# A change to a kernel

A Trainium2 kernel in Tile. Each change is traced through the code before it is run; then its result is given, and at the end why.

## The inputs

From the reference program:

~~~python
D_MODEL = 1024
BATCH = 1
SEQ = 256
DEPTH = 2
GRID_W = 64
CTX_LEN = 256
EPS = 1e-6
HA = 4
DKA = 128
DVA = 128
CONV_K = 3
CHUNK_A = 64
HB = 4
DKB = 64
DVB = 128
GATE_RANK = 16
GATE_NORM = 16.0
CHUNK_B = 16
HC = 4
DKC = 64
DVC = 128
Q_BLOCK = 128
ROPE_THETA = 10000.0
D_FF = 2816
N_EXPERTS = 8
TOP_K = 2
N_DENSE = (DEPTH + 1) // 2
N_MOE = DEPTH // 2
CONV_CH = 2 * HA * DKA + HA * DVA
IN_SIZES = (HA * DKA, HA * DKA, HA * DVA, HA * DVA, 2 * HA, 2 * HA,
            HB * DKB, HB * DKB, HB * DVB, HB * DVB, 2 * GATE_RANK,
            2 * HC * DKC, 2 * HC * DKC, HC * DVC,
            3 * D_MODEL)
IN_COLS = sum(IN_SIZES)
kernel_name = 'hybrid_deltanet_gla_diffattn_moe_dit'
_drawn_inputs = setup_inputs
def setup_inputs(seed: int = 0) -> dict:
    key = jax.random.key(seed)
    ks = iter(jax.random.split(key, 40))
    f32 = jnp.float32
    def nrm(shape, scale):
        return jax.random.normal(next(ks), shape, f32) * scale
    def gain(shape):
        return 1.0 + nrm(shape, 0.02)
    dt = jnp.exp(jax.random.uniform(next(ks), (DEPTH, 2, HA), f32, math.log(1e-3), math.log(1e-1)))
    return {
        'x': nrm((BATCH, SEQ, D_MODEL), 1.0),
        'c': nrm((BATCH, D_MODEL), 1.0),
        'ctx': nrm((BATCH, CTX_LEN, D_MODEL), 1.0),
        'c_ctx': nrm((D_MODEL,), 1.0),
        'w_mod': nrm((DEPTH, D_MODEL, 6 * D_MODEL), 0.5 * D_MODEL ** -0.5),
        'b_mod': nrm((DEPTH, 6 * D_MODEL), 0.01),
        'norm1_g': gain((DEPTH, D_MODEL)),
        'norm2_g': gain((DEPTH, D_MODEL)),
        'w_in': nrm((DEPTH, D_MODEL, IN_COLS), D_MODEL ** -0.5),
        'conv_a': nrm((DEPTH, CONV_K, CONV_CH), CONV_K ** -0.5),
        'a_log': jnp.log(jax.random.uniform(next(ks), (DEPTH, 2, HA), f32, 1.0, 16.0)),
        'dt_bias': dt + jnp.log(-jnp.expm1(-dt)),
        'gn_a': gain((DEPTH, DVA)),
        'w_gate2': nrm((DEPTH, 2, GATE_RANK, HB * DKB), GATE_RANK ** -0.5),
        'b_gate': nrm((DEPTH, 2, HB * DKB), 0.1),
        'gn_b': gain((DEPTH, DVB)),
        'lam_c': nrm((DEPTH, 4, DKC), 0.1),
        'gn_c': gain((DEPTH, DVC)),
        'w_o_a': nrm((DEPTH, HA * DVA, D_MODEL), (HA * DVA) ** -0.5),
        'w_o_b': nrm((DEPTH, HB * DVB, D_MODEL), (HB * DVB) ** -0.5),
        'w_o_c': nrm((DEPTH, HC * DVC, D_MODEL), (HC * DVC) ** -0.5),
        'w_out': nrm((DEPTH, D_MODEL, D_MODEL), D_MODEL ** -0.5),
        'ffn_w1': nrm((N_DENSE, D_MODEL, D_FF), D_MODEL ** -0.5),
        'ffn_w3': nrm((N_DENSE, D_MODEL, D_FF), D_MODEL ** -0.5),
        'ffn_w2': nrm((N_DENSE, D_FF, D_MODEL), D_FF ** -0.5),
        'router_w': nrm((N_MOE, D_MODEL, N_EXPERTS), D_MODEL ** -0.5),
        'moe_w1': nrm((N_MOE, N_EXPERTS, D_MODEL, D_FF), D_MODEL ** -0.5),
        'moe_w3': nrm((N_MOE, N_EXPERTS, D_MODEL, D_FF), D_MODEL ** -0.5),
        'moe_w2': nrm((N_MOE, N_EXPERTS, D_FF, D_MODEL), D_FF ** -0.5),
        'final_g': gain((D_MODEL,)),
    }
def setup_inputs(seed=0):
    import zlib
    import numpy as np
    out = dict(_drawn_inputs(seed))
    spreads = {}
    factors = {'norm1_g': 4.164,
     'norm2_g': 8.078,
     'gn_a': 6.517,
     'b_gate': 3.369,
     'gn_b': 5.965,
     'gn_c': 47.56,
     'final_g': 8.472}
    for name, (base, spread) in spreads.items():
        noise = np.random.default_rng([zlib.crc32(name.encode()), seed]).standard_normal(out[name].shape)
        drawn = base * np.exp(spread * noise) if base else spread * noise
        out[name] = __import__('jax').numpy.asarray(drawn.astype(out[name].dtype))
    for name, factor in factors.items():
        out[name] = (out[name] * factor).astype(out[name].dtype)
    return out
~~~

## The kernel

This version passes the check below. Parts that the changes do not touch are left out, as marked.

~~~python
import math
from contextlib import ExitStack
import numpy as np
import concourse.bass as bass
import concourse.tile as tile
from concourse import mybir
F32 = mybir.dt.float32
F32R = mybir.dt.float32r
U8 = mybir.dt.uint8
I32 = mybir.dt.int32
AF = mybir.ActivationFunctionType
OP = mybir.AluOpType
AX = mybir.AxisListType
DM = 1024
NT = 512
EPS = 1e-6
LEVELS = (64, 32, 16, 8, 4, 2, 1)
N_CH, N_SM, N_SD = 14, 8, 4
MOE_RAW = (1, 0, 0, 1, 0, 0)
MOE_PART = (1, 1, 1, 0)
def _fm(a, k):
    return a.reshape(k, 128, a.shape[-1]).transpose(1, 0, 2)
def _rows(v):
    return np.broadcast_to(v.reshape(1, -1), (128, v.size))
PAR = {}
def _par_cols():
    o = 0
    sizes = [("cc", 16), ("fin", 8), ("rout", 64)]
    for l in range(2):
        sizes += [(f"bmod{l}", 48), (f"n1{l}", 8), (f"n2{l}", 8), (f"conv{l}", 36), (f"gna{l}", 1),
                  (f"gnb{l}", 1), (f"gnc{l}", 1), (f"alog{l}", 8), (f"dtb{l}", 8), (f"lam{l}", 4)]
    for n, s in sizes:
        PAR[n] = (o, o + s)
        o += s
    return o
PAR_W = _par_cols()
CST = {}
for _i, (_n, _s) in enumerate([("ident", 128), ("tri0", 128), ("tri1", 128), ("neg0", 128),
                               ("neg1", 128), ("perm", 128), ("iota", 128), ("cos", 256), ("sin", 256), ("e8", 8)]):
    _o = max([v[1] for v in CST.values()], default=0)
    CST[_n] = (_o, _o + _s)
CST_W = max(v[1] for v in CST.values())
def _constants():
    t = np.arange(128)[:, None]
    x = np.arange(128)[None, :]
    c = np.zeros((128, CST_W), np.float32)
    def put(n, v):
        a, b = CST[n]
        c[:v.shape[0], a:b] = v
# ... lines 50 to 84 left out
    w[1] = w[0][:, ::-1, ::-1]
    wl = w.transpose(2, 0, 1, 3).reshape(128, 2, 1152)
    dm = (np.arange(128) % 32 >= 16)
    mk = np.zeros((128, 2 * 7 * 64 + 4), np.float32)
    mk[:, :896] = m.transpose(2, 0, 1, 3).reshape(128, 896)
    mk[:, 896] = dm
    return c, np.ascontiguousarray(wl), mk
UNITS = ([(0, i) for i in range(2)] + [(512, i) for i in range(2)] + [(1024, i) for i in range(2)]
         + [(1536, i) for i in range(2)] + [(2064, 0), (2320, 0)] + [(3088, 0), (3088, 1)]
         + [(3632, 0), (3632, 1), (4144, 0), (4144, 1)] + [(2576, 0), (2576, 1)] + [(4656, 0), (4656, 1)]
         + [(5168 + 1024 * j, n) for n in range(4) for j in range(3)])
U_QA, U_KA, U_VA, U_ZA, U_QB, U_KB, U_RB, U_QC, U_KC, U_VB, U_VC, U_G = 0, 2, 4, 6, 8, 9, 10, 12, 14, 16, 18, 20
def _pack(i):
# ... lines 98 to 102 left out
    def put(n, v):
        p, q = PAR[n]
        par[:, p:q] = v.reshape(128, q - p)
# ... lines 106 to 120 left out
    a["bg"] = np.stack([_rows(i["b_gate"][l]) for l in range(2)])
    a["cst"], a["wl"], a["mk"] = _constants()
    w2 = np.zeros((32, 2, 2, 256), f)
    for l in range(2):
        for d in range(2):
            w2[d * 16:(d + 1) * 16, l, d] = i["w_gate2"][l, d]
    a["w2g"] = w2.reshape(32, 1024)
    a["wmod"] = np.ascontiguousarray(i["w_mod"].reshape(2, 8, 128, 24, 256).transpose(0, 3, 2, 1, 4)).reshape(2, 24, 128, 2048)
    win = np.empty((2, 32, 128, 8, 256), f)
# ... lines 130 to 156 left out
class Prog:
    def __init__(self, tc, I, out, es, dbg=None, stop=None):
        self.tc, self.nc, self.I, self.out, self.dbg, self.stop = tc, tc.nc, I, out, dbg, stop
        self.cp = es.enter_context(tc.tile_pool(name="cst", bufs=1))
        self.st = es.enter_context(tc.tile_pool(name="stream", bufs=1))
        self.wk = es.enter_context(tc.tile_pool(name="work", bufs=1))
        self.pp = es.enter_context(tc.tile_pool(name="psum", bufs=1, space=bass.MemoryType.PSUM))
    def ch(self, shape, name, dt=F32):
        return self.wk.tile([128] + shape, dt, name=name, tag="c", bufs=N_CH)
    def sm(self, shape, name, dt=F32):
        return self.wk.tile([128] + shape, dt, name=name, tag="s", bufs=N_SM)
    def sd(self, shape, name, dt=F32):
        return self.wk.tile([128] + shape, dt, name=name, tag="d", bufs=N_SD)
    def ti(self, shape, name, dt=F32):
        return self.wk.tile([128] + shape, dt, name=name, tag="t", bufs=9)
    def pm(self, shape=(512,), name="pm"):
        return self.pp.tile([128] + list(shape), F32, name=name, tag="mm", bufs=3)
    def pq(self, shape=(512,), name="pq"):
        return self.pp.tile([128] + list(shape), F32, name=name, tag="q", bufs=5)
    def con(self, shape, name, dt=F32):
        return self.cp.tile(shape, dt, name=name, bufs=1)
    def dump(self, name, ap):
        if self.dbg is not None and name in self.dbg:
            self.nc.sync.dma_start(self.dbg[name], ap)
    def load(self, src, shape, tag="raw"):
        n = shape[0]
        if tag == "raw":
            r = self.st.tile([128] + shape, F32, name="raw", tag="raw", bufs=2)
        else:
            r = self.ch(shape, "rawc")
        self.nc.sync.dma_start(r, src.rearrange("p (a b) -> p a b", a=n))
        return r
    def part(self, v):
        nc = self.nc
        h = self.st.tile(list(v.shape), F32R, name="whi", tag="hi", bufs=3)
        l = self.st.tile(list(v.shape), F32R, name="wlo", tag="lo", bufs=3)
        nc.scalar.copy(h, v)
        nc.vector.tensor_sub(l, v, h.bitcast(F32))
        return h, l
    def split(self, hi, lo, src, n_src=None):
        self.nc.scalar.copy(hi, src)
        self.nc.vector.tensor_sub(lo, src, hi.bitcast(F32))
    def mm3(self, p, wh, wl, ah, al, first, last):
        mm = self.nc.tensor.matmul
        mm(p, wh, ah, start=first, stop=False)
        mm(p, wh, al, start=False, stop=False)
        mm(p, wl, ah, start=False, stop=last)
    def setup(self):
        nc, I = self.nc, self.I
        par = self.con([128, PAR_W], "par")
        nc.sync.dma_start(par[:, :PAR["bmod1"][0]], I["par"][:, :PAR["bmod1"][0]])
        self.P = lambda n: par[:, PAR[n][0]:PAR[n][1]]
        cst = self.con([128, CST_W], "cstt")
        nc.sync.dma_start(cst, I["cst"])
        self.C = lambda n: cst[:, CST[n][0]:CST[n][1]]
        self.par = par
        ones = self.con([128, 128], "ones")
        nc.vector.memset(ones, 1.0)
        self.ones = ones
        cb = self.con([128, 4], "cb")
        for k, v in enumerate((EPS, math.log(128 ** -0.5), 1.0, 0.0)):
            nc.vector.memset(cb[:, k:k + 1], v)
        self.eps, self.lnq, self.one, self.zero = (cb[:, k:k + 1] for k in range(4))
        cs = self.con([128, 8, 2], "cs")
        nc.scalar.activation(cs, self.P("cc").rearrange("p (k c) -> p k c", c=2), AF.Silu)
        self.cs = cs
        self.exp_tables()
        self.mod = [self.con([128, 48, 2], f"mod{l}") for l in range(2)]
        self.A = {}
    def setup2(self):
        nc, I = self.nc, self.I
        nc.sync.dma_start(self.par[:, PAR["bmod1"][0]:], I["par"][:, PAR["bmod1"][0]:])
        mk = self.con([128, 900], "mk", U8)
        r = self.st.tile([128, 900], F32, name="raw", tag="raw", bufs=2)
        nc.sync.dma_start(r, I["mk"])
        nc.vector.tensor_copy(mk, r)
        self.mask = mk[:, :896].rearrange("p (d l i) -> p d l i", d=2, l=7)
        self.dmask = mk[:, 896:897]
        wl = self.con([128, 2, 1152], "wlr", F32R)
        for d in range(2):
            r = self.st.tile([128, 1152], F32, name="raw", tag="raw", bufs=2)
            nc.sync.dma_start(r, I["wl"][:, d])
            nc.scalar.copy(wl[:, d], r)
        self.wl = wl
        w2 = self.con([32, 1024], "w2t")
        nc.sync.dma_start(w2, I["w2g"])
        self.w2 = w2
        self.nlam = []
        for l in range(2):
            lam = self.P(f"lam{l}").rearrange("p (a b) -> p a b", a=2)
            t = self.ti([2], "lamt")
            nc.vector.tensor_mul(t, lam[:, :, 0], lam[:, :, 1])
            q = self.pq((2,))
            nc.tensor.matmul(q, self.ones, t, start=True, stop=True)
            s = self.ti([2], "lams")
            nc.scalar.activation(s, q, AF.Exp)
            nl = self.con([128, 1], f"nlam{l}")
            li = 0.8 - 0.6 * math.exp(-0.3 * l)
            nc.vector.tensor_sub(nl, s[:, 1:2], s[:, 0:1])
            nc.vector.tensor_scalar(nl, nl, -li, None, op0=OP.add)
            self.nlam.append(nl)
            g = self.con([128, 1], f"gnc{l}")
            nc.vector.tensor_scalar(g, self.P(f"gnc{l}"), 1.0 - li, None, op0=OP.mult)
            self.A["gnc", l] = g
    def mod_unit(self, l, u):
        nc = self.nc
        w = self.load(self.I["wmod"][l, u], [8, 256])
        p = self.pm()
        for k in range(8):
            nc.tensor.matmul(p[:2, :256], self.cs[:, k], w[:, k], start=k == 0, stop=k == 7)
        r = self.wk.tile([128, 256], F32, name="modr", tag="mr", bufs=2)
        nc.scalar.copy(r[:2], p[:2, :256])
        q = self.pm()
        for a in range(2):
            nc.tensor.transpose(q[:, 2 * a:2 * a + 2], r[:2, a * 128:(a + 1) * 128], self.C("ident")[:2, :2])
        b = self.P(f"bmod{l}")[:, 2 * u:2 * u + 2]
        nc.vector.tensor_add(self.mod[l][:, 2 * u:2 * u + 2, :], q[:, :4].rearrange("p (a b) -> p a b", a=2),
                             b[:, :, None].to_broadcast([128, 2, 2]))
    def mod_a(self, l, i):
        nc = self.nc
        a = self.con([128, 8, 2], f"A{l}{i}")
        s = (1 if i == 1 else 4) * 8
        nc.vector.scalar_tensor_tensor(a, self.mod[l][:, s:s + 8], 1.0,
                                       self.P(f"n{i}{l}")[:, :, None].to_broadcast([128, 8, 2]),
                                       op0=OP.add, op1=OP.mult)
        self.A[l, i] = a
    def exp_tables(self):
        self.tc.keep_in_program_order(self.nc.scalar.preload_act_table_set("natural_log_exp_and_others"))
    def sigmoid(self, dst, x):
        nc = self.nc
        nc.scalar.activation(dst, x, AF.Exp, scale=-1.0)
        nc.scalar.activation(dst, dst, AF.Ln, bias=self.one)
        nc.scalar.activation(dst, dst, AF.Exp, scale=-1.0)
    def rstd(self, ps, n, scale, bias=None):
        nc = self.nc
        t = self.sd([512], "rs")
        nc.scalar.activation(t[:, :n], ps, AF.Ln, bias=self.eps, scale=scale)
        nc.scalar.activation(t[:, :n], t[:, :n], AF.Exp, bias=self.zero if bias is None else bias, scale=-0.5)
        return t
    def norm_stats(self, x):
        nc = self.nc
        p = self.pq()
        for k in range(0, 8, 2):
            sq = self.sd([2, 256], "sq")
            nc.scalar.activation(sq, x[:, k:k + 2], AF.Square)
            for a in range(2):
                nc.tensor.matmul(p[:, :256], self.ones, sq[:, a], start=k + a == 0, stop=k + a == 7)
        return self.rstd(p[:, :256], 256, 1.0 / DM)
    def norm_mod(self, l, i, x, c0):
        nc = self.nc
        A = self.A[l, i]
        s = 0 if i == 1 else 24
        B = self.mod[l][:, s:s + 8]
        n = 512 - c0
        per = 2048 // n
        HH, HL = [], []
        for H, nm in ((HH, "hh"), (HL, "hl")):
            for j in range(8 // per):
                t = self.ch([per, n], nm, F32R)
                H += [t[:, k] for k in range(per)]
        for (a, b, m) in ((0, 256, 1), (256, 512, 0)):
# ... lines 318 to 331 left out
    def proj(self, l, u, H, c0=0, c1=512):
        hh, hl = H
        w = self.load(self.I["win"][l, u], [8, 256])
        for c in range(2):
            wh, wl = self.part(w[:, :, c * 128:(c + 1) * 128])
            p = self.pm()
            for k in range(8):
                self.mm3(p[:, :c1 - c0], wh[:, k], wl[:, k], hh[k][:, c0:c1], hl[k][:, c0:c1], k == 0, k == 7)
            yield p[:, :c1 - c0]
    def proj_tok(self, l, u, H, dst):
        nc = self.nc
        hh, hl = H
        for c in range(2):
            w = self.load(self.I["win"][l, u + c], [8, 256])
            ws = [self.part(w[:, 4 * j:4 * j + 4]) for j in range(2)]
            for t in range(4):
                p = self.pm()
                s = slice(t * 128, (t + 1) * 128)
                for k in range(8):
                    wh, wl = ws[k // 4]
                    self.mm3(p[:, :256], hh[k][:, s], hl[k][:, s], wh[:, k % 4], wl[:, k % 4], k == 0, k == 7)
                nc.scalar.copy(dst[:, t, c * 256:(c + 1) * 256], p[:, :256])
    def a_proj(self, l, H):
        nc = self.nc
        conv = self.P(f"conv{l}").rearrange("p (c k) -> p c k", k=3)
        T = {}
        for n, u0, c0 in (("k", U_KA, 0), ("v", U_VA, 0), ("q", U_QA, 256 * l)):
            nt = 512 - c0
            T[n] = self.ch([4, nt], n + "T")
            ct = {"q": 0, "k": 4, "v": 8}[n]
            for u in range(2):
                for c, p in enumerate(self.proj(l, u0 + u, H, c0)):
# ... lines 364 to 376 left out
                    if n != "v":
                        sq = self.sd([512], "sq")
                        nc.scalar.activation(sq[:, :nt], d, AF.Square)
                        ps = self.pq()
                        nc.tensor.matmul(ps[:, :nt], self.ones, sq[:, :nt], start=True, stop=True)
                        rs = self.rstd(ps[:, :nt], nt, 1.0, self.lnq if n == "q" else None)
                        nc.vector.tensor_mul(d, d, rs[:, :nt])
        self.T = T
    def small_proj(self, l, H):
        nc = self.nc
        hh, hl = H
        wh, wl = self.part(self.load(self.I["wsm"][l], [8, 48]))
        p = self.pm()
        for k in range(8):
            self.mm3(p[:48], wh[:, k], wl[:, k], hh[k], hl[k], k == 0, k == 7)
        smt = self.con([48, 512], "smt")
        nc.scalar.copy(smt, p[:48])
        self.glr = smt
        q = self.pq((4, 48))
        for t in range(4):
            nc.tensor.transpose(q[:, t], smt[:, t * 128:(t + 1) * 128], self.C("ident")[:48, :48])
        X = self.sm([4, 16], "X")
        nc.vector.tensor_scalar(X[:, :, 0:8], q[:, :, 32:40], -1.0, None, op0=OP.mult)
# ... lines 400 to 411 left out
        D = {n: self.con([128, 2, 4, 4], n) for n in ("beta", "gc", "negc", "bk", "egl")}
# ... lines 413 to 426 left out
    def a_rows(self, d, tt):
        R = self.pq((4, 128), "R")
        for h in range(4):
            self.nc.tensor.transpose(R[:, h], self.D["gc"][:, d, tt, h:h + 1].to_broadcast([128, 128]),
                                     self.C("ident"))
        return R
    def a_prep(self, l):
# ... lines 434 to 442 left out
        for tt in range(4):
# ... lines 444 to 448 left out
        for tt in range(4):
# ... lines 450 to 456 left out
            G = self.pq((4, 128), "G")
            for h in range(4):
                nc.tensor.matmul(G[:, h], T["k"][:, h, cs], T["k"][:, h, cs], start=True, stop=True)
            if out:
                QK = self.pq((4, 128), "QK")
                for h in range(4):
                    nc.tensor.matmul(QK[:, h], T["k"][:, h, cs], T["q"][:, h, qs], start=True, stop=True)
            for d in range(2):
                R = self.a_rows(d, tt)
                E = self.sm([4, 128], "E")
# ... lines 467 to 476 left out
    def a_inv(self, s):
        nc = self.nc
        U = s["U"]
# ... lines 480 to 515 left out
        Q = W1.rearrange("p a i j -> p (a i j)").rearrange("p (d m j) -> p d m j", d=2, m=16)
# ... lines 517 to 526 left out
        for size in (32, 64):
            nm = 512 // size
            for m0 in range(0, 16, nm):
                for d in range(2):
# ... lines 531 to 534 left out
                    V = self.sm([nm, size], "V")
                    rng = []
                    for pr in range(64 // size):
                        r0 = pr * 2 * size
                        lo, hi = slice(r0, r0 + size), slice(r0 + size, r0 + 2 * size)
                        J, K = (lo, hi) if d == 0 else (hi, lo)
# ... lines 541 to 545 left out
                    for J, K, qj in rng:
                        for n, m in enumerate(ms):
                            mm(x[J, n], V[K, n], U[d][K, m, K], start=True, stop=True)
                        nc.vector.tensor_scalar(U[d][J, mv, K], x[J], -1.0, None, op0=OP.mult)
                    if size == 32:
                        J, K, qj = rng[d]
                        y = self.pq((nm, size), "y")
                        for n, m in enumerate(ms):
                            mm(y[K, n], U[d][K, m, K], V[K, n], start=True, stop=True)
                        nc.scalar.activation(Q[K, d, mv, qj], y[K], AF.Copy, scale=-1.0)
    def a_scan(self, l, s):
        nc, D, T = self.nc, self.D, self.T
        t0 = 2 * l
        oT = self.ch([4, 512 - 256 * l], "oTa")
        mm = nc.tensor.matmul
        bc = lambda n, d, tt: D[n][:, d, tt][:, :, None].to_broadcast([128, 4, 128])
        S = [None, None]
        wT = {}
        order = [[0, 1, 2, 3], [1, 0, 3, 2]]
        def wt(i, d):
            tt = order[d][i]
            X = self.sm([4, 128], "Xs")
            nc.vector.tensor_mul(X, s["U"][d][:, 4 * tt:4 * tt + 4], bc("negc", d, tt))
            p = self.pq((4, 128), "w")
            for h in range(4):
                mm(p[:, h], s["k"][:, tt, h], X[:, h], start=True, stop=True)
            wT[d] = self.sm([4, 128], "wT")
            nc.scalar.copy(wT[d], p)
        for i in range(4):
            for d in range(2):
# ... lines 576 to 580 left out
                V = self.pq((4, 128), "V")
# ... lines 582 to 591 left out
                if out:
                    vn = self.sm([4, 128], "vn")
                    nc.vector.tensor_mul(vn, V, bc("beta", d, tt))
                    if i:
                        R = self.a_rows(d, tt)
# ... lines 597 to 604 left out
                    if i % 2 == 0:
                        nc.scalar.copy(oT[:, :, qs], o)
                    else:
                        nc.vector.tensor_add(oT[:, :, qs], oT[:, :, qs], o)
                if i < 3:
                    Sn = self.sm([4, 128], "S")
                    if not i:
                        nc.scalar.copy(Sn, sp)
                    else:
                        for h in range(4):
# ... lines 615 to 618 left out
    def head_out(self, l, oT, gn, H, u, name):
# ... lines 620 to 622 left out
        if l == 0:
            yh = self.ch([4, 512], "yh", F32R)
            yl = self.ch([4, 512], "yl", F32R)
        else:
            y = self.ch([2, 4, 256], "yhl", F32R)
            yh, yl = y[:, 0], y[:, 1]
        for h in range(4):
            o = oT[:, h]
            if u is not None and h % 2 == 0:
                pz = self.proj(l, u + h // 2, H, c0)
            sq = self.sd([512], "sq")
            nc.scalar.activation(sq[:, :n], o, AF.Square)
            ps = self.pm()
            nc.tensor.matmul(ps[:, :n], self.ones, sq[:, :n], start=True, stop=True)
            if u is None:
                rs = self.rstd(ps[:, :n], n, 1.0 / 128)
                nc.vector.scalar_tensor_tensor(o, o, gn, rs[:, :n], op0=OP.mult, op1=OP.mult)
            else:
                pv = next(pz)
                z = self.sd([512], "z")
                nc.scalar.activation(z[:, :n], pv, AF.Exp, scale=-1.0)
                nc.vector.scalar_tensor_tensor(o, o, gn, pv, op0=OP.mult, op1=OP.mult)
# ... lines 645 to 648 left out
                nc.vector.tensor_mul(o, o, z[:, :n])
            self.split(yh[:, h], yl[:, h], o)
        if self.dbg is not None and f"{name}{l}" in self.dbg:
            nc.sync.dma_start(self.dbg[f"{name}{l}"][:, :, c0:512], oT)
        return yh, yl
    def delta(self, l, H):
        self.small_proj(l, H)
        self.a_proj(l, H)
        s = self.a_prep(l)
        self.a_inv(s)
        return self.a_scan(l, s)
    def gla_proj(self, l, H):
        nc = self.nc
        q0 = 256 * l
        qk = self.ch([2, 2, 512], "qkB")
        for n, u, c0, sc in ((0, U_QB, q0, 0.125), (1, U_KB, 0, 1.0)):
            for c, p in enumerate(self.proj(l, u, H, c0)):
                nc.scalar.activation(qk[:, n, c, c0:512], p, AF.Copy, scale=sc)
        vB = self.ch([4, 512], "vB")
        self.proj_tok(l, U_VB, H, vB)
        return qk, vB
    def gla(self, l, H, qkv):
        nc = self.nc
        mm = nc.tensor.matmul
        qk, vB = qkv
        oT = self.ch([4, 512 - 256 * l], "oTb")
        S = [None, None]
        G = {}
        bg = self.con([128, 512], "bg")
        nc.sync.dma_start(bg, self.I["bg"][l])
        def logdecay(tt):
            p = self.pq()
            nc.tensor.matmul(p, self.glr[0:32, tt * 128:(tt + 1) * 128], self.w2[:, l * 512:(l + 1) * 512],
                             start=True, stop=True)
            x = self.sm([512], "gx")
            nc.vector.tensor_add(x, p, bg)
            e = self.sm([512], "ge")
            nc.scalar.activation(e, x, AF.Abs)
            nc.scalar.activation(e, e, AF.Exp, scale=-1.0)
            nc.scalar.activation(e, e, AF.Ln, bias=self.one)
            nc.vector.scalar_tensor_tensor(x, x, 0.0, e, op0=OP.min, op1=OP.subtract)
            self.split(gg[:, tt % 2, 0], gg[:, tt % 2, 1], x)
            G[tt] = gg[:, tt % 2]
        for g in range(2):
            out = l == 0 or g == 1
            gg = self.ch([2, 2, 512], "gg", F32R)
            logdecay(2 * g)
            logdecay(2 * g + 1)
            for i in range(2):
                first = g == 0 and i == 0
                last = g == 1 and i == 1
                for d in range(2):
                    t = i if d == 0 else 1 - i
                    tt = 2 * g + t
                    cs = slice(tt * 128, (tt + 1) * 128)
                    Sn = None if last else self.sm([2, 128], "Sb")
                    q = [qk[:, 0, hp, cs] for hp in range(2)]
                    k = [qk[:, 1, hp, cs] for hp in range(2)]
                    rows = [slice(0, 64), slice(64, 128)]
                    egl = [None, None]
                    kq = self.sm([4, 128], "kq")
                    kt, qe = [kq[:, 0], kq[:, 1]], [kq[:, 2], kq[:, 3]]
                    if out:
                        AT = self.sm([2, 2, 128], "ATb")
                        AT = [AT[:, 0], AT[:, 1]]
# ... lines 714 to 723 left out
                    for j, (c0, c1) in enumerate(((0, 3), (3, 6), (6, 9)) if out else ((0, 2),)):
                        FK, FQ = [None, None], [None, None]
                        for hp in range(2):
                            gs = slice(d * 256 + hp * 128, d * 256 + (hp + 1) * 128)
                            f = self.pq((3, 128), "F")
                            w = self.wl[:, d, c0 * 128:c1 * 128]
                            fv = f[:, :c1 - c0]
                            mm(fv, G[tt][:, 0, gs], w, start=True, stop=False)
                            mm(fv, G[tt][:, 1, gs], w, start=False, stop=True)
                            F = self.sm([3, 128], "Fe")
                            nc.scalar.activation(F[:, :c1 - c0], fv, AF.Exp, scale=1.0 / 16)
                            if j == 0:
                                if not last:
                                    kg = self.sm([128], "kg")
                                    nc.vector.tensor_mul(kg, k[hp], F[:, 1])
                                    tp = self.pq((128,), "tp")
                                    nc.tensor.transpose(tp, kg, self.C("ident"))
                                    nc.scalar.copy(kt[hp], tp)
                                    egl[hp] = self.ti([1], "eglb")
                                    nc.gpsimd.tensor_copy(egl[hp], F[:, 0, 127:128] if d == 0 else F[:, 0, 0:1])
# ... lines 744 to 766 left out
                    if out:
                        for a, r in enumerate(rows):
# ... lines 769 to 775 left out
                            if i == 0:
                                nc.scalar.copy(ov, o)
                            else:
                                nc.vector.tensor_add(ov, ov, o)
                    if not last:
                        sp = self.pq((2, 128), "sp")
                        for hp in range(2):
# ... lines 783 to 785 left out
                            if first:
                                nc.scalar.copy(Sn[:, hp], sp[:, hp])
                            else:
                                nc.vector.scalar_tensor_tensor(Sn[:, hp], S[d][:, hp], egl[hp], sp[:, hp],
# ... lines 790 to 792 left out
    def diff_proj(self, l, H):
        nc = self.nc
        q0 = 256 * l
        mm = nc.tensor.matmul
        T = []
        for n, u0, c0, sc in (("q", U_QC, q0, 0.125), ("k", U_KC, 0, 1.0)):
            t = self.ch([4, 512 - c0], n + "C")
            T.append(t)
            for u in range(2):
                for c, p in enumerate(self.proj(l, u0 + u, H, c0)):
                    h = 2 * u + c
                    if c0 == 0:
                        nc.scalar.activation(t[:, h, 0:256], p[:, 0:256], AF.Copy, scale=sc)
                    raw = self.sd([256], "ra")
                    nc.scalar.activation(raw, p[:, 256 - c0:512 - c0], AF.Copy, scale=sc)
                    pp = self.pm()
                    mm(pp[:, :256], self.C("perm"), raw, start=True, stop=True)
                    r2 = self.sd([256], "rb")
                    nc.vector.tensor_mul(r2, pp[:, :256], self.C("sin"))
                    nc.vector.tensor_mul(raw, raw, self.C("cos"))
# ... lines 813 to 817 left out
    def diff(self, l, H, qkv):
# ... lines 819 to 822 left out
        for qt in range(2 * l, 4):
# ... lines 824 to 826 left out
            for h in range(4):
# ... lines 828 to 845 left out
                PT = self.sm([4, 128], "PT")
# ... lines 847 to 851 left out
    def residual(self, x, k, p, c0, gate):
        nc = self.nc
        for a, b, m in ((0, 256, 1), (256, 512, 0)):
            if a < c0:
                continue
            xv = x[a // 256][:, k]
            nc.vector.scalar_tensor_tensor(xv, p[:, a - c0:b - c0], gate[:, k, m:m + 1], xv, op0=OP.mult, op1=OP.add)
# ... lines 859 to 862 left out
        yh, yl = y
# ... lines 864 to 881 left out
    def wide(self, l, name, dt=F32):
        n = 512 - 256 * l
        per = 2048 // n
        ts = [self.ch([per, n], name, dt) for _ in range(8 // per)]
        return [ts[k // per][:, k % per] for k in range(8)]
    def mix_out(self, l, m, x):
# ... lines 888 to 892 left out
        for pr in range(4):
            w = self.load(self.I["wout"][l, pr], [8, 256])
            for c in range(2):
                wh, wl = self.part(w[:, :, c * 128:(c + 1) * 128])
                p = self.pm()
                for k in range(8):
                    self.mm3(p[:, :n], wh[:, k], wl[:, k], mh[k], ml[k], k == 0, k == 7)
                self.residual(x, 2 * pr + c, p[:, :n], c0, self.mod[l][:, 16:24])
    def ffn(self, x, H):
        nc = self.nc
        hh, hl = H
        for half in range(2):
            mh = [self.ch([4, 512], "fh", F32R) for _ in range(3)]
            ml = [self.ch([4, 512], "fl", F32R) for _ in range(3)]
            for u in range(11):
                w = self.load(self.I["f13"][half * 11 + u], [8, 256])
                ps = []
                for c in range(2):
                    wh, wl = self.part(w[:, :, c * 128:(c + 1) * 128])
                    p = self.pm()
                    for k in range(8):
                        self.mm3(p, wh[:, k], wl[:, k], hh[k], hl[k], k == 0, k == 7)
                    ps.append(p)
                s = self.sm([512], "si")
# ... lines 917 to 919 left out
            for n in range(8):
# ... lines 921 to 923 left out
                for k in range(11):
                    wh, wl = ws[k // 6]
                    self.mm3(p, wh[:, k % 6], wl[:, k % 6], mh[k // 4][:, k % 4], ml[k // 4][:, k % 4], k == 0, k == 10)
                self.residual(x, n, p, 0, self.mod[0][:, 40:48])
    def route(self, H):
        nc = self.nc
        hh, hl = H
        mm = nc.tensor.matmul
        rt = self.sm([2, 8, 8], "rt", F32R)
        self.split(rt[:, 0], rt[:, 1], self.P("rout").rearrange("p (k e) -> p k e", e=8))
# ... lines 934 to 938 left out
        lt = self.sm([256], "lt")
        nc.scalar.copy(lt[:8], p[:8, :256])
        q = self.pq((2, 8))
        for t in range(2):
            nc.tensor.transpose(q[:, t], lt[:8, t * 128:(t + 1) * 128], self.C("ident")[:8, :8])
        R = {n: self.con([128, 2, 8], n) for n in ("lg", "oh1", "oh2", "sel", "gate", "pos")}
        lg = R["lg"]
# ... lines 946 to 949 left out
        e8 = self.C("e8")[:, None].to_broadcast([128, 2, 8])
        for j, oh in enumerate((R["oh1"], R["oh2"])):
            m = mx[:, j]
            nc.vector.tensor_reduce(m, lg, axis=AX.X, op=OP.max)
            nc.vector.tensor_tensor(oh, lg, b8(m), op=OP.is_equal)
            nc.vector.tensor_mul(oh, oh, e8)
            mi = self.ti([2], "mi")
            nc.vector.tensor_reduce(mi, oh, axis=AX.X, op=OP.max)
            nc.vector.tensor_tensor(oh, oh, b8(mi), op=OP.is_equal)
            if j == 0:
                nc.vector.scalar_tensor_tensor(lg, oh, -3.0e38, lg, op0=OP.mult, op1=OP.add)
        w = self.ti([3, 2], "w")
        nc.vector.tensor_sub(w[:, 0], mx[:, 1], mx[:, 0])
# ... lines 963 to 977 left out
        nc.vector.tensor_sub(R["pos"], q[:, 0:2], sel)
        R["most"] = self.con([128, 1], "most")
        nc.vector.tensor_reduce(R["most"], q[:, 2], axis=AX.X, op=OP.max)
        self.R = R
        ht = []
        for n, h in enumerate((hh, hl)):
            t_ = self.ch([2, 1024], "ht", F32R)
            for t in range(2):
                for j in range(2):
                    p = self.pq((4, 128))
                    for k in range(4):
                        nc.tensor.transpose(p[:, k], h[4 * j + k][:, t * 128:(t + 1) * 128].bitcast(F32),
                                            self.C("ident"))
                    nc.scalar.copy(t_[:, t, j * 512:(j + 1) * 512], p.rearrange("p a b -> p (a b)"))
            ht.append(t_)
        self.ht = ht
    def raw_tag(self):
        self.n_raw = (self.n_raw + 1) % len(MOE_RAW)
        return "raw" if MOE_RAW[self.n_raw] else "c"
    def part_moe(self, v):
        self.n_part = (self.n_part + 1) % len(MOE_PART)
        if MOE_PART[self.n_part]:
            return self.part(v)
        nc = self.nc
        t = self.ch([2] + list(v.shape[1:]), "wp", F32R)
        h, l = t[:, 0], t[:, 1]
        nc.scalar.copy(h, v)
        nc.vector.tensor_sub(l, v, h.bitcast(F32))
        return h, l
    def experts(self, base, x):
        nc, R = self.nc, self.R
        mm = nc.tensor.matmul
        pos = R["pos"]
        if base:
            pos = self.ti([2, 8], "pos2")
            nc.vector.tensor_scalar(pos, R["pos"], -float(base), None, op0=OP.add)
        def gather(e):
            oh = self.sm([2, 2, 128], "oh", F32R)
            for t in range(2):
                for a in range(2):
                    nc.vector.tensor_scalar(oh[:, t, a], self.C("iota"), pos[:, t, e + a:e + a + 1],
                                            R["sel"][:, t, e + a:e + a + 1], op0=OP.is_equal, op1=OP.mult)
            ohT = self.sm([2, 256], "ohT", F32R)
            p = self.pm((2, 256))
            for a in range(2):
                for t in range(2):
                    nc.tensor.transpose(p[:, a, t * 128:(t + 1) * 128], oh[:, t, a].bitcast(F32), self.C("ident"))
            nc.scalar.copy(ohT, p)
            q = self.pm((2,))
            for a in range(2):
                for t in range(2):
                    mm(q[:, a:a + 1], oh[:, t, a].bitcast(F32), R["gate"][:, t, e + a:e + a + 1],
                       start=t == 0, stop=t == 1)
            gs = self.ti([2], "gs")
            nc.vector.tensor_copy(gs, q)
            hg = [self.ch([8, 256], "hg", F32R) for n in range(2)]
            G[e // 2] = hg, ohT, gs
            for k in range(0, 8, 2):
                for n in range(2):
                    p = self.pm((2, 256))
                    for a in range(2):
                        f = (k + a) * 128
                        for t in range(2):
                            mm(p[:, a], self.ht[n][:, t, f:f + 128], oh[:, t].rearrange("p a b -> p (a b)"),
                               start=t == 0, stop=t == 1)
                    nc.scalar.copy(hg[n][:, k:k + 2], p)
                yield
        def up(e, fb):
            hg = G[e // 2][0]
            es = slice((e % 2) * 128, (e % 2 + 1) * 128)
            p = self.pm()
            for j in range(2):
                w = self.load(self.I["m13"][e, fb, j], [4, 512], self.raw_tag())
                for k in range(4):
                    if k % 2 == 0:
                        wh, wl = self.part_moe(w[:, k:k + 2])
                    kk = 4 * j + k
                    self.mm3(p, hg[0][:, kk, es], hg[1][:, kk, es], wh[:, k % 2], wl[:, k % 2], kk == 0, kk == 7)
            s = self.sm([256], "ms")
            nc.scalar.activation(s, p[:, :256], AF.Silu)
            nc.vector.tensor_mul(s, s, p[:, 256:])
            return s
        def down(e, fb, s):
            if fb == 0:
                Y[e] = [self.pq((512,), "y") for _ in range(2)]
            tp = self.pq((2, 128), "tp")
            for a in range(2):
                nc.tensor.transpose(tp[:, a], s[:, a * 128:(a + 1) * 128], self.C("ident"))
            m = self.sm([2, 2, 128], "mt", F32R)
            nc.scalar.copy(m[:, 0], tp)
            nc.vector.tensor_sub(m[:, 1], tp, m[:, 0].bitcast(F32))
            w = self.load(self.I["m2"][e, fb], [2, 1024], self.raw_tag())
            for a in range(2):
                wh, wl = self.part_moe(w[:, a])
                for b in range(2):
                    bs = slice(b * 512, (b + 1) * 512)
                    self.mm3(Y[e][b], m[:, 0, a], m[:, 1, a], wh[:, bs], wl[:, bs],
                             fb == 0 and a == 0, fb == 10 and a == 1)
        def back(e):
            ohT, gs = G[e // 2][1:]
            for b in range(2):
                f = self.sm([512], "yf")
                nc.vector.tensor_scalar(f, Y[e][b], gs[:, e % 2:e % 2 + 1], None, op0=OP.mult)
                yh, yl = self.sm([512], "yh", F32R), self.sm([512], "yl", F32R)
                self.split(yh, yl, f)
                for c in range(2):
                    p = self.pm((2, 256))
                    for a in range(2):
                        fs = slice((2 * c + a) * 128, (2 * c + a + 1) * 128)
                        mm(p[:, a], yh[:, fs], ohT[:, e % 2], start=True, stop=False)
                        mm(p[:, a], yl[:, fs], ohT[:, e % 2], start=False, stop=True)
                    for a in range(2):
                        k = 4 * b + 2 * c + a
                        nc.vector.scalar_tensor_tensor(x[:, k], p[:, a], self.mod[1][:, 40 + k, 0:1], x[:, k],
                                                       op0=OP.mult, op1=OP.add)
        G, Y = {}, {}
        for _ in gather(0):
            pass
        prev, nxt = None, None
        for e in range(8):
            for fb in range(11):
                s = up(e, fb)
                if prev:
                    down(*prev)
                prev = (e, fb, s)
                if fb == 2 and e:
                    back(e - 1)
                if fb == 4 and e % 2 and e < 7:
                    nxt = gather(e + 1)
                if nxt:
                    next(nxt, None)
            if e == 6 and not base:
                R["cnt"] = self.con([128, 1], "cnt", I32)
                self.tc.keep_in_program_order(nc.vector.tensor_copy(R["cnt"], R["most"]))
        down(*prev)
        back(7)
    def moe(self, x, H):
        nc, tc = self.nc, self.tc
        self.route(H)
        self.n_raw = self.n_part = 0
        self.experts(0, x)
        with tc.If(nc.values_load(self.R["cnt"][0:1, 0:1], min_val=0, max_val=256) > 128):
            self.experts(128, x)
    def load_x(self):
        x = [self.ch([8, 256], f"x{j}") for j in range(2)]
        for j in range(2):
            self.nc.sync.dma_start(x[j], self.I["x"][j])
        return x
    def run(self):
# ... lines 1127 to 1133 left out
        for l in range(2):
            H = self.norm_mod(l, 1, x, 0)
# ... lines 1136 to 1169 left out
            if l == 0:
                H = self.norm_mod(l, 2, x, 0)
# ... lines 1172 to 1177 left out
            else:
                H = self.norm_mod(l, 2, x, 256)
                self.moe(x[1], H)
        else:
            self.exp_tables()
            rs = self.norm_stats(x[1])
            o = self.ch([8, 256], "o")
            for k in range(8):
                nc.vector.scalar_tensor_tensor(o[:, k], x[1][:, k], self.P("fin")[:, k:k + 1],
                                               rs[:, :256], op0=OP.mult, op1=OP.mult)
            nc.sync.dma_start(self.out, o)
def program(tc, I, out, dbg=None, stop=None):
    with ExitStack() as es:
        Prog(tc, I, out, es, dbg, stop).run()
def kernel(**inputs):
    import concourse.bacc as _bacc
# ... lines 1194 to 1197 left out
    for name, a in packed.items():
        a = np.ascontiguousarray(a)
        arrays[f"in_{name}_dram"] = a
        args[name] = nc.dram_tensor(f"in_{name}_dram", a.shape, mybir.dt.from_np(a.dtype), kind="ExternalInput").ap()
    out = nc.dram_tensor("out_0_dram", (128, 8, 256), F32, kind="ExternalOutput").ap()
    with tile.TileContext(nc) as tc:
        program(tc, args, out)
    r = _run(nc, [arrays], core_ids=[0])
# ... lines 1206 to 1208 left out
~~~

## The check

Each version is built for the chip and then run in the instruction-level simulator with its race detector on. The run must end, and the outputs must be finite and agree with the reference within bounds. A version can fail by a data race, a semaphore race, a deadlock, NaN or inf, wrong values, a read of memory that it has not written, or a refusal by the build. The simulator fills memory that was never written with NaN and refuses most reads of bytes that still belong to an earlier tile. Tile gives a tile its slot at its first write; tiles of one tag take their slots in the order in which the code first writes them, while other ready work may be reordered; a deadlock over slots is found when the kernel is built.

## Change 1, to the kernel above

~~~diff
--- before.py
+++ after.py
@@ -1011,13 +1011,16 @@
         if base:
             pos = self.ti([2, 8], "pos2")
             nc.vector.tensor_scalar(pos, R["pos"], -float(base), None, op0=OP.add)
+        big = [self.ch([8, 256], "hg", F32R) for _ in range(2)]
+        HG = [[[t[:, k:k + 2] for k in range(0, 8, 2)] for t in big],
+              [[self.sm([2, 256], "hg", F32R) for _ in range(4)] for _ in range(2)]]
         def gather(e):
-            oh = self.sm([2, 2, 128], "oh", F32R)
+            oh = self.sd([2, 2, 128], "oh", F32R)
             for t in range(2):
                 for a in range(2):
                     nc.vector.tensor_scalar(oh[:, t, a], self.C("iota"), pos[:, t, e + a:e + a + 1],
                                             R["sel"][:, t, e + a:e + a + 1], op0=OP.is_equal, op1=OP.mult)
-            ohT = self.sm([2, 256], "ohT", F32R)
+            ohT = self.sd([2, 256], "ohT", F32R)
             p = self.pm((2, 256))
             for a in range(2):
                 for t in range(2):
@@ -1030,7 +1033,7 @@
                        start=t == 0, stop=t == 1)
             gs = self.ti([2], "gs")
             nc.vector.tensor_copy(gs, q)
-            hg = [self.ch([8, 256], "hg", F32R) for n in range(2)]
+            hg = HG[e // 2 % 2]
             G[e // 2] = hg, ohT, gs
             for k in range(0, 8, 2):
                 for n in range(2):
@@ -1040,7 +1043,7 @@
                         for t in range(2):
                             mm(p[:, a], self.ht[n][:, t, f:f + 128], oh[:, t].rearrange("p a b -> p (a b)"),
                                start=t == 0, stop=t == 1)
-                    nc.scalar.copy(hg[n][:, k:k + 2], p)
+                    nc.scalar.copy(hg[n][k // 2], p)
                 yield
         def up(e, fb):
             hg = G[e // 2][0]
@@ -1052,8 +1055,8 @@
                     if k % 2 == 0:
                         wh, wl = self.part_moe(w[:, k:k + 2])
                     kk = 4 * j + k
-                    self.mm3(p, hg[0][:, kk, es], hg[1][:, kk, es], wh[:, k % 2], wl[:, k % 2], kk == 0, kk == 7)
-            s = self.sm([256], "ms")
+                    self.mm3(p, hg[0][kk // 2][:, kk % 2, es], hg[1][kk // 2][:, kk % 2, es], wh[:, k % 2], wl[:, k % 2], kk == 0, kk == 7)
+            s = self.sd([256], "ms")
             nc.scalar.activation(s, p[:, :256], AF.Silu)
             nc.vector.tensor_mul(s, s, p[:, 256:])
             return s
@@ -1063,7 +1066,7 @@
             tp = self.pq((2, 128), "tp")
             for a in range(2):
                 nc.tensor.transpose(tp[:, a], s[:, a * 128:(a + 1) * 128], self.C("ident"))
-            m = self.sm([2, 2, 128], "mt", F32R)
+            m = self.sd([2, 2, 128], "mt", F32R)
             nc.scalar.copy(m[:, 0], tp)
             nc.vector.tensor_sub(m[:, 1], tp, m[:, 0].bitcast(F32))
             w = self.load(self.I["m2"][e, fb], [2, 1024], self.raw_tag())
@@ -1076,9 +1079,9 @@
         def back(e):
             ohT, gs = G[e // 2][1:]
             for b in range(2):
-                f = self.sm([512], "yf")
+                f = self.sd([512], "yf")
                 nc.vector.tensor_scalar(f, Y[e][b], gs[:, e % 2:e % 2 + 1], None, op0=OP.mult)
-                yh, yl = self.sm([512], "yh", F32R), self.sm([512], "yl", F32R)
+                yh, yl = self.sd([512], "yh", F32R), self.sd([512], "yl", F32R)
                 self.split(yh, yl, f)
                 for c in range(2):
                     p = self.pm((2, 256))
~~~

### Trace

1. The diff, hunk by hunk.
 - Hunk 1: `HG` is built at the head of `experts`. `HG[0]` is two `[8, 256]` tiles of tag "c", viewed as four pairs each. `HG[1]` is eight `[2, 256]` tiles of tag "s" (bufs `N_SM` = 8). In `gather`, `oh` and `ohT` move from tag "s" to tag "d" (bufs `N_SD` = 4).
 - Hunk 2: `hg = HG[e // 2 % 2]` replaces two fresh "c" tiles per pair of experts.
 - Hunk 3: the copy out of PSUM writes `hg[n][k // 2]`.
 - Hunk 4: `up` reads `hg[0][kk // 2][:, kk % 2, es]`, and `ms` moves to "d".
 - Hunk 5: `mt` in `down` moves to "d".
 - Hunk 6: `yf`, `yh`, `yl` in `back` move to "d".

2. Shapes and indices. `HG[0][n][k // 2]` is `t[:, k:k + 2]`, shape [128, 2, 256], and `HG[1][n][k // 2]` is a whole [128, 2, 256] tile. `p = self.pm((2, 256))` has the same shape. For k = 0, 2, 4, 6 the index is 0, 1, 2, 3. In `up`, kk = 0 reads pair 0 row 0, kk = 3 reads pair 1 row 1, kk = 7 reads pair 3 row 1. These are the rows that the old `[:, kk, es]` named. Every pair is written before its reads: `gather(0)` is drained by the `for` loop, and a later gather receives its four `next` calls at fb = 4, 5, 6, 7 of the odd expert, before the next expert's `up`. Indexing closes.

3. Slot sizes. `oh` and `mt` are 2·2·128·4 = 2048 bytes per partition, as are `ohT`, `yf`, `yh`, `yl` and each `HG[1]` tile; `ms` is 1024. Tags "s" and "d" already hold tiles of 512 fp32, for instance `self.sd([512], "rs")` and `self.sm([512], "si")`. The slots do not grow, so space closes.

4. Does reusing `HG[0]` for `gather(4)` overwrite data still in use? It is written during e = 3, from fb = 4. Its former readers are `up(0, *)` and `up(1, *)`, earlier in the code, and Tile tracks write-after-read on a tile. `HG[1]` is filled by `gather(2)`, read in e = 2 and 3, then refilled by `gather(6)` during e = 5. The order holds.

5. Can eight `HG[1]` tiles starve tag "s"? They take all eight slots at their first writes, during e = 1. After the diff every former "s" user in `experts` (`oh`, `ohT`, `ms`, `mt`, `yf`, `yh`, `yl`) is on "d". Earlier "s" tiles of `route`, such as `rt` and `lt`, have their printed uses before `experts`; some lines of `route` are left out. Nothing else printed in `experts` asks for "s". No cycle shows in that tag.

6. Tag "d" has four slots, so lifetimes are laid out next.
 - `oh`: from the start of a gather to its last matmuls at k = 6.
 - `ohT`: from the gather until `back` of the odd expert of the pair, because `back` does `ohT, gs = G[e // 2][1:]` and multiplies by `ohT[:, e % 2]`.
 - `ms`: from `up(e, fb)` until the transposes in the matching `down`, one iteration later.
 - `mt`: within one `down`.
 - `yf`, `yh`, `yl`: within one `b` of `back`.

7. First trips, e = 0. `gather(0)` writes `oh0` and `ohT0`; `oh0` is released once the generator is drained. At fb = 1, live are `ohT0`, `ms(0,0)`, `ms(0,1)` and then `mt(0,0)`: four. This fits.

8. At e = 1, fb = 2, `back(0)` runs with `ohT0` and `ms(1,2)` held, plus `yf`, `yh`, `yl`: five. Is this already a deadlock? The last readers of `ms(1,2)` are the transposes of `down(1, 2, ...)`, which come later in the code. They need only a "q" slot. At that point tag "q" holds `Y[0]` (2) and `Y[1]` (2), and the fifth slot is free once `tp(1,1)` has been read. The transposes are ready work and may be moved ahead, which frees `ms(1,2)` for `yl`. So this place can be passed by reordering, and it is not a certain failure.

9. At e = 1, fb = 4, `nxt = gather(e + 1)` starts `gather(2)`, and the following `next` writes `oh2` and `ohT2`. Held now: `ohT0`, `ms(1,4)`, `oh2`, `ohT2`, four slots. `ms(1,5)` has to wait for the transposes of `ms(1,4)`, then `mt(1,4)` for those of `ms(1,5)`. Again these are transposes that ready-work reordering can bring forward, with "q" holding only `Y[1]` and the `tp` tiles. It is tight, but passable.

10. At e = 2, fb = 2, `back(1)` runs. `G[0]` still supplies `ohT0`, whose last readers are the matmuls `mm(p[:, a], yh[:, fs], ohT[:, e % 2], ...)` and the `yl` matmuls of this very `back(1)`, through b = 1. `ohT2` was first written in e = 1, earlier in the tag's order. It is read by `back(2)` at e = 3 and `back(3)` at e = 4, so it cannot be released here. Two of the four "d" slots are therefore fixed.

11. What does b = 0 need at once? `nc.vector.tensor_scalar(f, Y[e][b], ...)` first writes `yf`. `self.split(yh, yl, f)` runs `self.nc.scalar.copy(hi, src)`, the first write of `yh`, then `self.nc.vector.tensor_sub(lo, src, hi.bitcast(F32))`. That subtraction reads `yf` and `yh` and is the first write of `yl`. All three need slots at the same instruction: 2 + 3 = 5 slots against `N_SD, = 4`.

12. Can reordering open it, as in step 8? Suppose every `ms`, `mt` and `oh` has already been released. The four slots are then `ohT0`, `ohT2`, `yf`, `yh`.
 - `yf` and `yh` wait on the subtraction.
 - The subtraction waits on a slot for `yl`.
 - `ohT0` waits on matmuls that read `yl`.
 - `ohT2` waits on `back(3)`, whose own `yf`, `yh`, `yl` come later in the tag's order than this `yl`.

 No slot can be freed. If `ms(2,2)` still held one, the stop would come even earlier, at `yh`. In the passing code these lived in tag "s" with eight slots, where five fit, so the count agrees with that code passing.

13. Remaining places. The second `experts(128, x)` inside `tc.If` has the same shortage. The PSUM tags are unchanged in count, and matmul operands keep their F32R dtype and start partitions. `cnt` and `pos` are untouched. The left-out parts of `route` and `run` do not enter the count of step 11.

14. Weighing: steps 8 and 9 are only tight. Steps 10 to 12 are a closed cycle over the four "d" slots, independent of schedule, met at `back(1)`. Slots are assigned while the kernel is built, so the forecast is a deadlock found at the build, before any value is computed.

Verdict before the run: it deadlocks (chance of passing: 3 in 100).

### Result

The version deadlocked.

~~~text
DeadlockException: Deadlock detected!
Tile yl_16860 (needed by I-16862, InstTensorTensor from kernel.py::198) is waiting for a slot of tag 'd' of pool 'work' (bufs=4); all of that tag's slots are held by ohT_14847, ohT_16123, yf_16857, yh_16859.
Tile whi_16952 (needed by I-16954, InstTensorCopy from kernel.py::193) is waiting for a slot of tag 'hi' of pool 'stream' (bufs=3); all of that tag's slots are held by whi_16900, whi_16910, whi_16931.
Tile raw_17122 (needed by I-17123, InstDMACopy from kernel.py::187) is waiting for a slot of tag 'raw' (without tag= or offset=, a tile's tag is its name) of pool 'stream' (bufs=2); all of that tag's slots are held by raw_16973, raw_17047.
If the tiles on a line above must be live at the same time, raise bufs= for their tag or give some of them another tag.
  line 1206, in kernel: with tile.TileContext(nc) as tc:
~~~

## Trying a fix

Step 12 found this fault: `yl_16860` is the `yl` of `back(1)`, and `ohT_14847`, `ohT_16123`, `yf_16857`, `yh_16859` are its four holders. Both `ohT` generations must leave tag "d"; one shared "c" tile holds them without refilling tag "s".

~~~diff
--- before.py
+++ after.py
@@ -1015,4 +1015,5 @@
         HG = [[[t[:, k:k + 2] for k in range(0, 8, 2)] for t in big],
               [[self.sm([2, 256], "hg", F32R) for _ in range(4)] for _ in range(2)]]
+        OT = self.ch([2, 2, 256], "ohT", F32R)
         def gather(e):
             oh = self.sd([2, 2, 128], "oh", F32R)
@@ -1021,5 +1022,5 @@
                     nc.vector.tensor_scalar(oh[:, t, a], self.C("iota"), pos[:, t, e + a:e + a + 1],
                                             R["sel"][:, t, e + a:e + a + 1], op0=OP.is_equal, op1=OP.mult)
-            ohT = self.sd([2, 256], "ohT", F32R)
+            ohT = OT[:, e // 2 % 2]
             p = self.pm((2, 256))
             for a in range(2):
~~~

In code order tag "d" now peaks at four: `ms`, `yf`, `yh`, `yl` in `back`, or `oh`, two `ms` and `mt` during a gather. Each half of `OT` is rewritten after its pair's last `back`. The persistent "c" tiles of `experts` are two `big` and `OT`, below the four former `hg`; no pool grows. The remaining risk is a fault in later, unreached code, such as the second `experts` call. Chance of passing: 90 in 100.

The patched version passed the check.

The patch cures the fault for the check and was not run on a chip. It holds one "c" slot through each call of `experts` and gives up the move of `ohT` to "d". "must leave tag "d"" is too strong: with one `ohT` gone, the other plus `yf`, `yh`, `yl` make four, passable if `ms` goes early. "`oh`, two `ms` and `mt`" is three: the transposes end the older `ms` before `mt` is first written.

## Why change 1 failed

The deciding rule comes from the message and Tile's slot rule: a tile gets its slot at its first write, and a slot returns only after the last access. An instruction whose output needs a slot cannot run while every holder waits, directly or through the tag's order of first writes, on that output.

Before the change these tiles used tag "s", whose eight slots held all of them. The stalls in "hi" and "raw" were follow-on: both cleared with their counts unchanged.

On a chip. The build stops while the instructions are being ordered, so no program exists and nothing reaches a chip.

The trace in hindsight. Step 7 counts one tile too many, without effect on the verdict: the transposes that end `ms(0,0)` come before the first write of `mt(0,0)`, so three are live at once, not four. Steps 10 to 12 decided it and hold. The result settles the tight spots of steps 8 and 9: the build got past `back(0)` and the first writes of `gather(2)`, since both `ohT` tiles and a later `yf` hold slots. It also shows that no `ms`, `mt` or `oh` held a "d" slot at the stop, as step 12 supposed, and no line names tag "s", the worry of step 5. Step 5 rests partly on left-out lines of `route`. The shortage that step 13 sees in `experts(128, x)` was not reached in the failing version; the patched version lacks it, since that call also makes its own `OT`.

To carry over. When tiles move to another tag, count at each instruction its operands of that tag plus every other tile of that tag already written whose last access comes later, including tiles prefetched for the next round such as the second `ohT`. Then ask whether any holder can be released without the waiting tile.
